# A change to a kernel

A Trainium2 kernel in raw Bass. Each change is traced through the code before it is run; then its result is given, and at the end why.

## The inputs

From the reference program:

~~~python
D_MODEL = 1024
BATCH = 1
SEQ = 128
DEPTH = 1
DEC_BATCH = 1
DEC_SEQ = 256
PAST_LEN = 128
GRID_W = 64
EPS = 1e-6
GLA_HEADS = 4
GLA_DK = 64
GLA_DV = 128
GLA_GATE_RANK = 16
GLA_GATE_NORM = 16.0
GLA_CHUNK = 32
GLA_KEY_W = GLA_HEADS * GLA_DK
GLA_VAL_W = GLA_HEADS * GLA_DV
MLA_HEADS = 4
Q_LORA = 256
KV_LORA = 128
NOPE_DIM = 64
ROPE_DIM = 32
V_DIM = 128
QK_DIM = NOPE_DIM + ROPE_DIM
MLA_OUT_W = MLA_HEADS * V_DIM
ROPE_THETA = 10000.0
ATTN_BLOCK = 128
MIX_W = GLA_VAL_W + MLA_OUT_W
IN_WIDTHS = (GLA_KEY_W, GLA_KEY_W, GLA_VAL_W, GLA_VAL_W, GLA_GATE_RANK, GLA_GATE_RANK, Q_LORA, KV_LORA, ROPE_DIM)
D_IN = sum(IN_WIDTHS)
N_EXPERTS = 64
TOP_K = 8
N_GROUPS = 8
TOPK_GROUPS = 4
D_EXPERT = 256
ROUTED_SCALE = 2.5
MOE_BLOCK = 128
kernel_name = 'hybrid_gla_mla_moe_diffusion_step'
~~~

The reference program's inputs, by name, type and shape:

~~~text
x_prompt: float32 [1, 128, 1024]
x_sample: float32 [1, 256, 1024]
c: float32 [1, 1024]
state_gla_fwd: float32 [1, 1, 4, 64, 128]
state_gla_bwd: float32 [1, 1, 4, 64, 128]
cache_mla_ckv: float32 [1, 1, 128, 128]
cache_mla_krope: float32 [1, 1, 128, 32]
c_ctx: float32 [1024]
w_ada: float32 [1, 1024, 6144]
b_ada: float32 [1, 6144]
g_norm1: float32 [1, 1024]
g_norm2: float32 [1, 1024]
w_in: float32 [1, 1024, 1984]
w_gk_fwd: float32 [1, 16, 256]
b_gk_fwd: float32 [1, 256]
w_gk_bwd: float32 [1, 16, 256]
b_gk_bwd: float32 [1, 256]
g_gla_out: float32 [1, 128]
g_q_lora: float32 [1, 256]
w_uq: float32 [1, 256, 384]
g_kv_lora: float32 [1, 128]
w_ukv: float32 [1, 128, 768]
g_qk_q: float32 [1, 96]
g_qk_k: float32 [1, 96]
w_out: float32 [1, 1024, 1024]
w_router: float32 [1, 1024, 64]
b_router: float32 [1, 64]
w_exp_gate: float32 [1, 64, 1024, 256]
w_exp_up: float32 [1, 64, 1024, 256]
w_exp_down: float32 [1, 64, 256, 1024]
w_sh_gate: float32 [1, 1024, 256]
w_sh_up: float32 [1, 1024, 256]
w_sh_down: float32 [1, 256, 1024]
~~~

## The kernel

This version passes the check below. Parts that the changes do not touch are left out, as marked.

~~~python
from contextlib import ExitStack
import numpy as np
import concourse.bass as bass
from concourse import mybir
F32 = mybir.dt.float32
F32R = mybir.dt.float32r
BF16 = mybir.dt.bfloat16
I32 = mybir.dt.int32
ALU = mybir.AluOpType
ACT = mybir.ActivationFunctionType
AX = mybir.AxisListType
P = 128
D = 1024
NC = D // P
NT = 3
TOK = NT * P
# ... lines 17 to 27 left out
QTR = 32
QPU = P // QTR
PAIR = 2 * P
WIDE = 13
PINNED = (0, 1)
FREE = NE - len(PINNED)
# ... lines 34 to 36 left out
UNITS = NUNIT + 2
NJOB = NE + NOVER
QMAIN, QOVER = NMAIN * QPU, 2 * NOVER
GCOL = 2 * QPU + 2
def shape_constants():
    i = np.arange(P)
    ident = np.eye(P, dtype=np.float32)
    before = (i[:, None] <= i[None, :]).astype(np.float32)
    after = (i[:, None] >= i[None, :]).astype(np.float32)
    strict = (i[:, None] < i[None, :]).astype(np.float32)
    half = ROPE // 4
    freq = THETA ** (-np.arange(half, dtype=np.float32) / half)
    pos = np.arange(2 * P)
    ang = np.stack([(pos // GRID_W)[:, None] * freq, (pos % GRID_W)[:, None] * freq], 1)
# ... lines 51 to 54 left out
    spread = np.arange(PAIR) % 4 * 8 + np.arange(PAIR) // 4 % 8
    slot = np.broadcast_to(spread.astype(np.float32), (P, PAIR))
    earlier = np.broadcast_to((np.arange(NG)[None, :] < np.arange(NG)[:, None]).reshape(1, NG * NG), (P, NG * NG))
    over = np.broadcast_to(np.arange(NOVER).astype(np.float32), (P, NOVER))
    percol = np.arange(P)[:, None]
    last = 2 * NE * TOK
    key = -np.arange(NE).astype(np.float32)
    key[list(PINNED)] = -last * np.arange(1, len(PINNED) + 1)
    minus = np.broadcast_to(key, (P, NE))
    slots = np.where(np.isin(i, PINNED), SLOT + QTR, SLOT)[:, None]
    unit, quarter = np.arange(NMAIN)[:, None], np.arange(QPU)[None, :]
# ... lines 66 to 72 left out
    qoff = np.broadcast_to(QTR * np.concatenate([within, (np.arange(QOVER) % 2)[None]], 1), (P, QMAIN + QOVER))
# ... lines 74 to 76 left out
    mine = (i[:, None] // QTR == (np.arange(2 * QPU) % QPU)[None, :]).astype(np.float32)
    number = TOK - i[:, None] - P * np.arange(NT)[None, :]
    return np.ascontiguousarray(np.concatenate(
        [ident, before, after, strict, c, s, slot, earlier, np.ones((P, P)), token, mine, number,
         over, percol, minus, rankof, qoff, step, four, slots], 1).astype(np.float32))
CW = {}
_o = 0
for _n, _w in (("ident", P), ("before", P), ("after", P), ("strict", P), ("cos", 2 * ROPE), ("sin", 2 * ROPE),
               ("slot", PAIR), ("earlier", NG * NG), ("ones", P), ("token", TOK), ("mine", 2 * QPU), ("number", NT),
               ("over", NOVER), ("percol", 1), ("minus", NE), ("rankof", QMAIN), ("qoff", QMAIN + QOVER),
# ... lines 87 to 91 left out
LATE = ("token", "mine", "number", "over", "percol", "minus", "rankof", "qoff", "step", "four", "slots")
# ... lines 93 to 103 left out
def build(nc, A, O):
    ctx = ExitStack()
    with ctx:
        base = (nc.sbuf_base + 63) // 64 * 64
        def at(name, off, shape, dt=F32):
            return nc.alloc_sbuf_tensor_at(name, shape, dt, offset=base + int(off * KB))
# ... lines 110 to 162 left out
        slotrow = keep[:, 3 * P:3 * P + PAIR]
# ... lines 164 to 206 left out
        ps = ctx.enter_context(nc.psum_tensor("ps", [P, 8, 512], F32))
        names = ("warm_zero consts_in x_in cols_in w_mla_in w_qk_in w_v_in w_g_in w_u_in cache_in state_in brow_in bank0_zero modrow_zero "
                 "w_out_in silu_ready mod1_sb modT_done xn_ready h_ready xT_done xT_sb proj_done proj_sb "
                 "ada1_used misc_done misc_sb misc_act rn_in rn_ln rn_out cqn_ready ckv_ready gate_e gate_l gate_d "
# ... lines 211 to 213 left out
        S = {n: sem(n) for n in names}
# ... lines 215 to 226 left out
        slot_row = at("slot_row", 9, [P, 2], I32)
# ... lines 228 to 235 left out
        posq = at("posq", 5.5, [P, NT, UNITS * QPU])
        jobs = at("jobs", 9.5, [1, NJOB + 3], I32)
        gmov = at("gmov", 182, [P, NT, UNITS, GCOL], F32R)
# ... lines 239 to 243 left out
        xs = at("xs", 62, [P, NC, PAIR])
        ys = at("ys", 70, [P, 2, D], F32R)
        yscaled = at("yscaled", 70, [P, 2, D])
        pick = at("pick", 190, [P, NT, PAIR], F32R)
        place = at("place", 193, [P, 2, TOK], F32R)
        first_pick = at("first_pick", 193, [P, NT, P], F32R)
# ... lines 250 to 256 left out
        def lc(n):
            return late[:, LCW[n][0]:LCW[n][0] + LCW[n][1]]
        token, mine, number = lc("token"), lc("mine"), lc("number")
# ... lines 260 to 272 left out
            return a
        score, select, weight, picked = (rtile(NT, NE) for _ in range(4))
        top2 = rtile(NT * NG, 8)
        gscore, grank, gmask = rtile(NT, NG), rtile(NT, NG), rtile(NT, NG)
        gcmp, gcmp2 = rtile(NT, NG, NG), rtile(NT, NG, NG)
        top8 = rtile(NT, 8)
        wsum = rtile(NT)
        posp = rtile(NT, NE)
        ncol = rtile(2)
        rank, wide, narrow, cap, excess, ntile, base, end, pcount = (rtile(1) for _ in range(9))
        kcmp, ownm = rtile(NE), rtile(QMAIN)
        cmpc = rtile(TOK // SLOT)
        owner, owner2, offs = rtile(NOVER), rtile(NOVER), rtile(NOVER)
        poT, gaT = rtile(NT, P), rtile(NT, P)
        pcmp = rtile(NOVER // 4)
        slots = sm(4)
        gtok, gslot = slots[:, 0:2], slots[:, 2:4]
        next_slots = sm(4)
        gtmp = sm(2, 2 * QPU)
        maskb = rtb[:, 0:3 * NE].rearrange("p (t e) -> p t e", e=NE)
        strictb, onesb = rtb[:, 3 * NE:3 * NE + P], rtb[:, 3 * NE + P:3 * NE + 2 * P]
        slotsb, countb = rtb[:, 3 * NE + 2 * P:4 * NE + 2 * P], rtb[:, 4 * NE + 2 * P:]
        ss3, v3, r3, t3 = sm(NT), sm(NT), sm(NT), sm(NT)
        ssa, va = sm(1), sm(1)
# ... lines 297 to 303 stand in the diff
        gu_in = [sem(f"gu_in{k}") for k in range(2)]
        dn_in = [sem(f"dn_in{k}") for k in range(2)]
        block = ctx.enter_context(nc.Block())
        lat = [(0, 0), (1, 1), (1, 2)]
        misc = (["lrT"] + [f"z{k}" for k in range(4)] + ["ckvT", "cqT0", "cqT1"]
                + [f"kv{t}{n}" for t in range(4) for n in range(2)] + [f"qm{t}" for t in range(NT)]
                + [f"keyT{h}" for h in range(MH)] + [f"qryT{h}" for h in range(MH)]
                + ["A00", "A01", "kendT0", "kendT1", "U0", "U1", "p0T", "o0"] + [f"p1T{h}" for h in range(MH)]
                + ["pv0", "A10", "A11", "pv1", "o1", "mT00"] + [f"p2T{h}" for h in range(MH)]
                + ["A20", "A21", "pv2", "mT10", "o2", "mT20"]
                + ["pos", "key", "tabR", "tabP", "tabG", "tabJ", "tabK", "start"])
        misc_no = {n: k for k, n in enumerate(misc)}
        act_misc = ("kendT0", "kendT1", "U0", "U1", "p0T", "p1T0", "p1T1", "p1T2", "p1T3")
        act_no = {n: k + 1 for k, n in enumerate(act_misc)}
        freed_no, freed_all = {}, 0
        for n in misc:
            freed_all += n not in act_misc
            freed_no[n] = freed_all
        proj = ([f"mla{t}" for t in range(NT)] + [f"qk{k}" for k in range(4)] + [f"v{t}" for t in range(NT)]
                + ["g0", "g1", "s0"] + [f"s1{h}" for h in range(MH)] + ["g2"] + [f"s2{h}" for h in range(MH)])
        proj_no = {n: k for k, n in enumerate(proj)}
        wo = [f"wo{t}{n}" for t in range(NT) for n in range(2)] + [f"sg{t}" for t in range(NT)]
        wo_no = {n: k for k, n in enumerate(wo)}
        hr = [f"{n}{t}{x}" for t in range(NT) for n, x in (("h", 0), ("h", 1), ("r", ""))] \
# ... lines 328 to 330 left out
        PARTS = [slice(0, 2), slice(2, 4), slice(4, NC)]
# ... lines 332 to 351 left out
        def _(sp):
# ... lines 353 to 360 left out
            low, high = slice(0, NC // 2), slice(NC // 2, NC)
# ... lines 362 to 442 left out
            sp.dma_start(raw_dn[0][0][:], down_of(PINNED[0])).then_inc(dn_in[0], 16)
            for t in range(NT):
                if t == 2:
                    sp.wait_ge(S["wo_done"], wo_no["wo21"] + 1)
                    load_gu(0, PINNED)
                    sp.dma_start(raw_dn[0][1][:], down_of(PINNED[1])).then_inc(dn_in[0], 16)
# ... lines 449 to 462 left out
            for half in range(2):
                experts = experts_of(half + 2)
                if half:
                    sp.wait_ge(S["up_done"], 2)
                    load_gu(1, experts)
                else:
                    for k, part in enumerate(PARTS):
                        if k < len(PARTS) - 1:
                            sp.wait_ge(S["up_part"], k + 1)
                        else:
                            sp.wait_ge(S["up_done"], 1)
# ... lines 474 to 478 left out
            def next_weights(p):
                for half in range(2):
                    u = 2 * p + half
                    experts = experts_of(u + 2)
                    sp.wait_ge(S["up_done"], u + 1)
# ... lines 484 to 499 left out
        def _(pe):
            def mm(out, l, r, first, last):
                return nc.tensor.matmul(out, l, r, start=first, stop=last)
            def open_misc(n):
                k = misc_no[n]
                if k >= 3:
                    if misc[k - 3] in act_misc:
                        pe.wait_ge(S["misc_act"], act_misc.index(misc[k - 3]) + 1)
                    else:
                        pe.wait_ge(S["misc_sb"], freed_no[misc[k - 3]])
# ... lines 510 to 611 left out
            for k in range(4):
# ... lines 613 to 621 left out
                if k == 1:
                    pe.wait_ge(S["misc_sb"], freed_no["lrT"])
# ... lines 624 to 646 left out
            pe.wait_ge(S["misc_sb"], freed_no["ckvT"])
# ... lines 648 to 652 left out
            pe.wait_ge(S["misc_sb"], freed_no["cqT1"])
# ... lines 654 to 679 left out
            pe.wait_ge(S["misc_sb"], freed_no["qryT3"])
# ... lines 681 to 688 left out
            def gla_scores(t):
                o = [open_misc(f"A{t}{par}") for par in range(2)]
                last = [None, None]
                for hh in range(2):
                    for d in range(2):
                        for par in range(2):
                            r = slice(par * GDK, (par + 1) * GDK)
# ... lines 696 to 719 left out
            def prob_v(t):
                if t == 1:
                    pe.wait_ge(S["misc_act"], act_no["p1T3"])
                else:
                    pe.wait_ge(S["misc_sb"], freed_no["p2T3"])
# ... lines 725 to 774 left out
            def out_half(t, n, cs=range(NC)):
                k = wo_no[f"wo{t}{n}"]
                if cs[0] == 0:
                    pe.wait_ge(S["misc_sb"], freed_no[f"pv{t}"])
# ... lines 779 to 785 left out
                for c in cs:
                    if c == 4:
                        pe.wait_ge(S["misc_sb"], freed_no[f"mT{t}0"])
# ... lines 789 to 814 left out
            def shared_up(t, cs=range(NC)):
                if cs[0] == 0:
                    pe.wait_ge(S["shgu_in"], 32)
                    pe.wait_ge(S["wo_sb"], wo_no[f"sg{t}"] - 2)
                o = wbank(f"sg{t}")
                for c in cs:
                    last = mm(o, h2T[:, c, t * P:(t + 1) * P], w_shgu[:, :, c, :], c == 0, c == NC - 1)
                if cs[-1] == NC - 1:
                    last.then_inc(S["wo_done"], 1)
# ... lines 824 to 840 left out
            prob_v(1)
            scores(2)
            gla_out(1)
            mixed_t(0)
            pe.wait_ge(S["w_out_in"], 16)
            out_half(0, 0)
            prob_t(2, range(3))
            out_half(0, 1, range(1))
            prob_t(2, (3,))
            out_half(0, 1, range(1, 2))
            gla_scores(2)
            out_half(0, 1, range(2, NC))
            prob_v(2)
            mixed_t(1)
            gla_out(2)
            out_half(1, 0)
            mixed_t(2)
            out_half(1, 1, range(6))
            h2_t(0)
            out_half(1, 1, range(6, NC))
            router(0)
            out_half(2, 0, range(6))
            h2_t(1)
            out_half(2, 0, range(6, NC))
# ... lines 865 to 873 stand in the diff
                for k in range(first == 0, 2) if isinstance(first, int) else range(2):
                    for t in range(NT):
                        g = gmov[:, t, first + k, :] if isinstance(first, int) else gmov[:, t, bass.ds(first + k, 1), :].rearrange("p a b -> p (a b)")
                        last = mm(ps[:, bank, PAIR + k * GCOL:PAIR + (k + 1) * GCOL], pick[:, t, k * P:(k + 1) * P], g, t == 0, t == NT - 1)
                last.then_inc(S["gates_done"], 1)
            pe.wait_ge(S["mask_ready"], 1)
            pe.wait_ge(S["late_in"], 16)
            o = open_misc("pos")
            for t in range(NT):
                for b in range(t + 1):
                    last = mm(o[:, t * NE:(t + 1) * NE], strictb if b == t else onesb, maskb[:, b, :], b == 0, b == t)
            last.then_inc(S["misc_done"], 1)
            o = open_misc("key")
            for t in range(NT):
                mm(o[0:NE, 0:NE], slotsb, maskb[:, t, :], t == 0, False)
            mm(o[0:NE, 0:NE], ones[0:1, 0:NE], lc("minus")[0:1], False, True)
# ... lines 890 to 900 stand in the diff
                if n == "tabG":
                    pe.wait_ge(S["weight_ready"], NT)
# ... lines 903 to 912 stand in the diff
            for n, z in (("tabJ", poT), ("tabK", gaT)):
                o = open_misc(n)
                for t in range(NT):
                    last = mm(o[:, t * QMAIN:(t + 1) * QMAIN], z[0:NE, t, :], ownm[0:NE], True, True)
                last.then_inc(S["misc_done"], 1)
            pe.wait_ge(S["cnt_sb"], 1)
            o = open_misc("start")
            mm(o[0:NE, 0:1], strict[0:NE, 0:NE], ntile[0:NE], True, True).then_inc(S["misc_done"], 1)
            shared_up(2, range(3, NC))
            pe.wait_ge(S["pick_ready"], 1)
            pe.wait_ge(S["hr_sb"], hr_no["sa0"] + 1)
            gate_slots(0, 1)
            shared_turn(1)
            def over_tables():
                pe.wait_ge(S["owner_ready"], 1)
                o = open_rest("overR")
                mm(o[0:1, 0:NOVER], lc("percol")[0:NE], owner[0:NE], True, True)
                mm(o[0:1, NOVER:NOVER + 1], ntile[0:NE], ones[0:NE, 0:1], True, True).then_inc(S["rest_done"], 1)
                halves = owner[0:NE].unsqueeze(2).to_broadcast([NE, NOVER, 2])
                o = open_rest("overJ")
                for t in range(NT):
                    w = o[:, t * QOVER:(t + 1) * QOVER].rearrange("p (j h) -> p j h", h=2)
                    mm(w, poT[0:NE, t, :], halves, True, False)
                    last = mm(w, ones[0:NE], offs[0:NE].unsqueeze(2).to_broadcast([NE, NOVER, 2]), False, True)
# ... lines 937 to 942 left out
            def tokens_t(half, n, first=False):
                bank = 2 if first and n else 4 + 2 * half + n
                for c in range(4):
                    last = nc.tensor.transpose(ps[:, bank, c * P:(c + 1) * P], xg[:, half, 4 * n + c::NC], ident)
                last.then_inc(S["xt_done"], 1)
            def columns(wide):
                return ((0, 32, 0), (32, 64, 0), (64, 96, 0 if wide else 1), (96, P, 1))
            def up(p, half, wide):
                u = 2 * p + half
                pe.wait_ge(gu_in[half], 32 * p + 32)
                pe.wait_ge(S["gated"], u + 1)
                for c in range(NC):
                    if c == 0:
                        pe.wait_ge(S["xs_act"], 2 * p + half + 1)
                    if c == 4:
                        pe.wait_ge(S["xs_dve"], 2 * p + half + 1)
                    for a, b, j in columns(wide):
                        last = mm(ps[a:b, 0, :], xs[:, c, half * P + a:half * P + b], raw_gu[half][j][:, c, :], c == 0, c == NC - 1)
                    if isinstance(p, int) and half == 0 and c in (1, 3):
                        last.then_inc(S["up_part"], 1)
                last.then_inc(S["up_done"], 1)
            def turn(p, half, more):
                u = 2 * p + half
                pe.wait_ge(S["gated"], u + 2)
                pe.wait_ge(S["ast_ready"], u + 1)
                if more:
                    pe.wait_ge(S["next_ready"], p + 2)
# ... lines 970 to 982 left out
            def scatter(p, half, ks, rest_rows=0):
                i = 2 * p + half
                pe.wait_ge(S["place_ready"], i + 1)
# ... lines 986 to 988 left out
                for k in ks:
                    if half or k > 3:
                        pe.wait_ge(S["acc_done"], 6 * i + k - 3)
                    elif k == 2:
                        pe.wait_ge(S["xs_act"], 2 * p + 2)
                    elif k == 3:
                        pe.wait_ge(S["xs_dve"], 2 * p + 2)
                    t, n = k // 2, k % 2
                    for z in range(2):
                        last = mm(ps[:, 4 + (6 * half + k) % 4, :], place[:, 1 - half, t * P:(t + 1) * P],
                                  ys[:, z, n * 512:(n + 1) * 512], z == 0, z == 1)
                    last.then_inc(S["scat_done"], 1)
            def scaled(k, unit, opens):
                n, t = last_order[k]
                h = slice(n * 512, (n + 1) * 512)
                if opens:
                    mm(ps[:, last_bank[k], :], place[:, unit, t * P:(t + 1) * P], yhigh[:, min(t, 1), h], True, False)
                    return mm(ps[:, last_bank[k], :], place[:, unit, t * P:(t + 1) * P], ylow[:, min(t, 1), h], False, False)
                return mm(ps[:, last_bank[k], :], place[:, unit, t * P:(t + 1) * P].bitcast(F32), yscaled[:, min(t, 1), h], False, True)
            pe.sem_inc(S["turned"], 1)
            pe.sem_inc(S["y_done"], 2)
            pe.sem_inc(S["scat_done"], 6)
            pe.wait_ge(S["wo_sb"], wo_no["sg1"] + 1)
# ... lines 1012 to 1017 stand in the diff
            shared_turn(2)
            turn(0, 0, False)
            pe.wait_ge(S["misc_sb"], freed_all)
            pe.wait_ge(xg_in[1], 16)
            for n in range(2):
                tokens_t(1, n)
            pe.wait_ge(S["pick_ready"], 2)
            pe.wait_ge(S["ast_ready"], 2)
            gate_slots(2)
            pe.wait_ge(S["hr_sb"], len(hr))
            down(0, 0, False)
            up(0, 1, True)
            scatter(0, 1, range(3))
            turn(0, 1, True)
            scatter(0, 1, range(3, 6))
            for half in range(2):
                pe.wait_ge(xg_in[half], 32)
                for n in range(2):
                    pe.wait_ge(S["acc_done"], 9 + 2 * half + n)
                    tokens_t(half, n)
            def slots_ahead(p):
                pe.wait_ge(S["pick_ready"], p + 3)
                pe.wait_ge(S["ast_ready"], 2 * p + 3)
# ... lines 1041 to 1062 left out
            def tokens_copied(p):
                pe.wait_ge(S["xs_act"], 2 * p + 2)
                pe.wait_ge(S["xs_dve"], 2 * p + 2)
# ... lines 1066 to 1086 left out
            with pe.Fori(final, n_pairs) as p:
# ... lines 1088 to 1093 left out
                pe.wait_ge(S["place_ready"], 2 * p + 2)
# ... lines 1095 to 1103 left out
                pe.wait_ge(S["place_ready"], 2 * p + 3)
# ... lines 1105 to 1108 left out
        def _(act):
            chain = [0]
            def own(i):
                chain[0] += 1
                i.then_inc(S["act_chain"], 1)
                act.wait_ge(S["act_chain"], chain[0])
# ... lines 1115 to 1139 left out
            for t in range(NT):
                act.wait_ge(S["proj_done"], proj_no[f"mla{t}"] + 1)
                nc.scalar.copy(lrM[:, t], pbank(f"mla{t}")[:, 0:32].unsqueeze(1).to_broadcast([P, 4, 32])).then_inc(S["lr_sb"], 1)
# ... lines 1143 to 1151 left out
            act.wait_ge(S["misc_sb"], freed_no["z3"])
# ... lines 1153 to 1207 left out
            def norm2(t):
# ... lines 1209 to 1211 left out
                h = slice(512 if t == 2 else 0, D)
# ... lines 1213 to 1251 left out
            def silu(p, half):
                u = 2 * p + half
                act.wait_ge(S["up_done"], u + 1)
                act.wait_ge(S["gated"], u + 1)
                nc.scalar.activation(sil[:], ps[:, 0, 0:DE], ACT.Silu).then_inc(S["silu_done"], 1)
# ... lines 1257 to 1267 left out
            def tokens(p, half):
                act.wait_ge(S["xt_done"], 4 * p + 2 * half + 1)
                nc.scalar.copy(xs[:, 0:4, half * P:(half + 1) * P], ps[:, 4 + 2 * half, :].rearrange("p (c s) -> p c s", c=4))\
                    .then_inc(S["xs_act"], 1)
            act.sem_inc(S["ast_ready"], 1)
            tokens(0, 0)
# ... lines 1274 to 1276 left out
            tokens(0, 1)
# ... lines 1278 to 1280 left out
            act.wait_ge(S["up_done"], 2)
            tokens(1, 0)
            tokens(1, 1)
            high_y(0, 1)
            def pair(p):
# ... lines 1286 to 1290 left out
                act.wait_ge(S["up_done"], 2 * p + 2)
                tokens(p + 1, 0)
                tokens(p + 1, 1)
# ... lines 1294 to 1310 left out
        def _(dve):
            V = nc.vector
            chain = [0]
            def own(i):
                chain[0] += 1
                i.then_inc(S["dve_chain"], 1)
                dve.wait_ge(S["dve_chain"], chain[0])
# ... lines 1318 to 1328 left out
            def freed(i):
                i.then_inc(S["misc_sb"], 1)
# ... lines 1331 to 1350 left out
            own(V.tensor_reduce(ss1[:, 1:2], xsq[:], AX.X, ALU.add))
# ... lines 1352 to 1357 left out
            for h in range(2):
# ... lines 1359 to 1363 left out
                for j in range(2):
                    i = V.tensor_tensor(modc[:, j * NC + a:j * NC + b].rearrange("p (q m) s -> p q m s", m=2), turned[:, j],
                                        bcol[:, j, a:b].rearrange("p (q m) -> p q m", m=2).unsqueeze(3).to_broadcast([P, 2, 2, 2]), ALU.add)
                own(i)
                own(V.scalar_tensor_tensor(scale1[:, a:b], modc[:, NC + a:NC + b, :], 1.0, g1col[:, a:b].unsqueeze(2).to_broadcast([P, 4, 2]),
# ... lines 1369 to 1402 left out
            own(V.scalar_tensor_tensor(decay_m[:], decay_m[:], 0.0, decay_p[:], ALU.min, ALU.subtract))
# ... lines 1404 to 1411 left out
            V.tensor_copy(gsm[:, 2, :].unsqueeze(2), seg_p[:, :, P - 1:P]).then_inc(S["gate_e"], 1)
            dve.wait_ge(S["gate_e"], 1)
            own(V.tensor_tensor(seg_p[:, 6:12, :], seg_m[:, 6:12, :], seg_p[:, 6:12, :], ALU.subtract))
            mid = P // 2 - 1
            V.tensor_copy(gsm[:, 0, 0:6].unsqueeze(2), seg_p[:, 0:6, mid:mid + 1])
            V.tensor_tensor(gsm[:, 0, 6:12].unsqueeze(2), seg_p[:, 6:12, mid:mid + 1], gsm[:, 2, 6:12].unsqueeze(2), ALU.add)
            V.tensor_tensor(gsm[:, 1, 0:6].unsqueeze(2), seg_p[:, 0:6, P - 1:P], seg_p[:, 0:6, mid:mid + 1], ALU.subtract)
            V.tensor_scalar(gsm[:, 1, 6:12].unsqueeze(2), seg_p[:, 6:12, mid:mid + 1], -1.0, None, ALU.mult)
            V.tensor_tensor(seg_m, seg_p, seg_p[:, :, mid:mid + 1].to_broadcast([P, 12, P]), ALU.subtract)\
# ... lines 1421 to 1435 left out
            def qk_norm(z, n, ss, v, t, r, gain, first):
# ... lines 1437 to 1439 left out
                own(V.tensor_reduce(ss.rearrange("p t h -> p (t h)"), q, AX.X, ALU.add))
# ... lines 1441 to 1444 left out
                own(V.tensor_tensor(w, w, r.rearrange("p t h -> p (t h)").unsqueeze(2).to_broadcast([P, n * MH, QK]), ALU.mult))
                own(V.tensor_tensor(w, w, gain.unsqueeze(1).to_broadcast([P, n * MH, QK]), ALU.mult))
                for k in range(2):
                    rot = z[:, 1 + k, :, NOPE:]
                    c = tc("cos")[:, k * ROPE:(k + 1) * ROPE].unsqueeze(1).to_broadcast([P, MH, ROPE])
# ... lines 1450 to 1455 left out
                    for half in range(2):
                        last = V.tensor_tensor(b4[:, :, :, half, :], r4[:, :, :, 1 - half, :],
                                               s[:, :, half, :].unsqueeze(1).to_broadcast([P, MH, 2, ROPE // 4]), ALU.mult)
# ... lines 1459 to 1482 left out
            for d in range(2):
                near = 1 if d == 0 else 2
                for b in range(2):
                    for hh in range(2):
                        r = slice(hh * GDK, (hh + 1) * GDK)
# ... lines 1488 to 1490 left out
            V.tensor_reduce(nmax[:, 0, :], pbank("s0").rearrange("p (h k) -> p h k", h=MH), AX.X, ALU.max, negate=True)\
                .then_inc(S["max_ready"], 1)
            def maxima(t, heads=range(MH)):
                for h in heads:
                    dve.wait_ge(S["proj_done"], proj_no[f"s{t}{h}"] + 1)
                    V.tensor_reduce(nmax[:, t, h:h + 1], pbank(f"s{t}{h}", TOK), AX.X, ALU.max, negate=True)\
                        .then_inc(S["max_ready"], 1)
            def gla_masks(t):
# ... lines 1499 to 1501 left out
                for par in range(2):
                    i = take(f"A{t}{par}").rearrange("p (a d j) -> p a d j", a=2, d=2)
                    masks = tconst[:, TCW["before"][0]:TCW["before"][0] + 2 * P].rearrange("p (d j) -> p d j", d=2)
                    freed(V.tensor_tensor(attn[:, par], i, masks.unsqueeze(1).to_broadcast([P, 2, 2, P]), ALU.mult))
# ... lines 1506 to 1513 left out
            def prob_scale(t, heads=range(MH)):
# ... lines 1515 to 1517 left out
                if t == 0:
                    V.tensor_tensor(prob0[:], prob0[:], rden[:, 0, :].unsqueeze(2).to_broadcast([P, MH, P]), ALU.mult)\
# ... lines 1520 to 1526 left out
            def mix_a(t):
                dve.wait_ge(S["misc_sb"], freed_no[f"o{t}"])
                own(V.tensor_tensor(osq[:], mixed[:, t, 0:512], mixed[:, t, 0:512], ALU.mult))
                own(V.tensor_reduce(sso[:, t, :], osq[:].rearrange("p (h w) -> p h w", h=GH), AX.X, ALU.add))
                V.tensor_scalar(vo[:, t], sso[:, t], 1.0 / GDV, EPS, ALU.mult, ALU.add).then_inc(S["rn_in"], 1)
            def mix_b(t):
# ... lines 1533 to 1535 left out
                own(V.tensor_tensor(og, og, ro[:, t, :].unsqueeze(2).to_broadcast([P, GH, GDV]), ALU.mult))
# ... lines 1537 to 1547 left out
            def far_state(d):
                near, far = (1, 2) if d == 0 else (2, 1)
                for b in range(2):
                    own(V.scalar_tensor_tensor(state1[:, 2 + d, b, :], state0[:, d, b, :], g(2, d, b, near), state1[:, 2 + d, b, :],
                                               ALU.mult, ALU.add))
                    for hh in range(2):
                        r = slice(hh * GDK, (hh + 1) * GDK)
# ... lines 1555 to 1578 left out
            def residual(t, ns=range(2)):
                s = min(t, 1)
                for n in ns:
                    h = slice(n * 512, (n + 1) * 512)
# ... lines 1583 to 1621 left out
            def route(a, b):
# ... lines 1623 to 1626 left out
                own(V.tensor_tensor(select[:, a:b], score[:, a:b], row("b_router").unsqueeze(1).to_broadcast([P, n, NE]), ALU.add))
# ... lines 1628 to 1630 left out
                g = slice(a * NG, b * NG)
                gs = gscore.rearrange("p t g -> p (t g)")[:, g]
                own(V.tensor_tensor(gs.unsqueeze(2), top2[:, g, 0:1], top2[:, g, 1:2], ALU.add))
                other = gscore[:, a:b].unsqueeze(2).to_broadcast([P, n, NG, NG])
                self_ = gscore[:, a:b].unsqueeze(3).to_broadcast([P, n, NG, NG])
                V.tensor_tensor(gcmp[:, a:b], other, self_, ALU.is_gt)
                own(V.tensor_tensor(gcmp2[:, a:b], other, self_, ALU.is_equal))
                tie = gcmp2[:, a:b].rearrange("p t g h -> p t (g h)")
                own(V.tensor_tensor(tie, tie, tc("earlier").unsqueeze(1).to_broadcast([P, n, NG * NG]), ALU.mult))
                own(V.tensor_tensor(gcmp[:, a:b], gcmp[:, a:b], gcmp2[:, a:b], ALU.add))
                gr = grank.rearrange("p t g -> p (t g)")[:, g]
                own(V.tensor_reduce(gr, gcmp[:, a:b].rearrange("p t g h -> p (t g) h"), AX.X, ALU.add))
                gm = gmask.rearrange("p t g -> p (t g)")[:, g]
                own(V.tensor_scalar(gm, gr, float(TOPG), 1.0, ALU.is_lt, ALU.subtract))
                s3 = select[:, a:b].rearrange("p t (g e) -> p (t g) e", e=8)
                own(V.scalar_tensor_tensor(s3, gm.unsqueeze(2).to_broadcast([P, n * NG, 8]), 1e30, s3, ALU.mult, ALU.add))
# ... lines 1647 to 1658 left out
            def weights(a, b):
                n = b - a
                if b == NT:
                    dve.wait_ge(S["mask_ready"], 1)
                own(V.tensor_tensor(weight[:, a:b], score[:, a:b], picked[:, a:b], ALU.mult))
                own(V.tensor_reduce(wsum[:, a:b], weight[:, a:b], AX.X, ALU.add))
                own(V.reciprocal(wsum[:, a:b], wsum[:, a:b]))
                V.scalar_tensor_tensor(weight[:, a:b], weight[:, a:b], SCALE_OUT,
                                       wsum[:, a:b].unsqueeze(2).to_broadcast([P, n, NE]), ALU.mult, ALU.mult).then_inc(S["weight_ready"], 1)
            norm2(1)
            V.tensor_copy(strictb, strict)
            V.tensor_copy(onesb, ones)
            V.tensor_scalar(slotsb, ones[:, 0:NE], float(NE), None, ALU.mult)
            V.memset(countb[:, 0:1], float(NE))
            V.memset(countb[:, 1:2], 1.0)
            route(0, 1)
            weights(0, 1)
            residual(2, (0,))
            route(1, 2)
            residual(2, (1,))
            norm2(2)
            weights(1, 2)
            dve.wait_ge(S["hr_done"], hr_no["h21"] + 1)
            V.tensor_copy(h2T[:, 4:8, 2 * P:3 * P], hbank("h21").rearrange("p (c j) -> p c j", c=4)).then_inc(S["h21_taken"], 1)
            dve.wait_ge(S["late_in"], 16)
            V.memset(gmov[:, :, 0:NUNIT, 2 * QPU + 1:].bitcast(F32), 0.0)
            V.tensor_copy(gmov[:, :, 0:NUNIT, 2 * QPU:2 * QPU + 1], number.unsqueeze(2).unsqueeze(3).to_broadcast([P, NT, NUNIT, 1]))
            route(2, NT)
            def shared_act(t):
                dve.wait_ge(S["sh_sil_ready"], t + 1)
                V.tensor_tensor(sh_a[t][:], wbank(f"sg{t}")[:, DE:], sh_sil[:], ALU.mult).then_inc(S["wo_sb"], 1)
                dve.wait_ge(S["wo_sb"], wo_no[f"sg{t}"] + 1)
# ... lines 1691 to 1729 stand in the diff
            V.tensor_scalar(wide[0:NE], rank[0:NE], float(WIDE), float(QTR), ALU.is_lt, ALU.mult)
            own(V.tensor_scalar(narrow[0:NE], rank[0:NE], float(FREE - WIDE), float(QTR), ALU.is_ge, ALU.mult))
            own(V.scalar_tensor_tensor(cap[0:NE], wide[0:NE], lc("slots")[0:NE], narrow[0:NE], ALU.add, ALU.subtract))
            own(V.tensor_tensor(excess[0:NE], ncol[0:NE, 1:2], cap[0:NE], ALU.subtract))
            own(V.tensor_scalar(cmpc[0:NE], lc("step")[0:NE], excess[0:NE], None, ALU.is_lt))
            V.tensor_reduce(ntile[0:NE], cmpc[0:NE], AX.X, ALU.add).then_inc(S["cnt_sb"], 1)
            dve.wait_ge(S["cnt_sb"], 1)
            shared_act(1)
            i = take("tabJ")
            freed(V.scalar_tensor_tensor(posq[:, :, QPU:QMAIN], i[:, 0:NT * QMAIN].rearrange("p (t j) -> p t j", t=NT)[:, :, QPU:], -1.0,
                                         off[:, :, QPU:QMAIN].to_broadcast([P, NT, QMAIN - QPU]), ALU.add, ALU.subtract))
            def gates(i, a, b):
                i = i[:, 0:NT * (b - a) * QPU].rearrange("p (t u j) -> p t u j", t=NT, j=QPU)
                if a == 0:
                    a, i = 1, i[:, :, 1:]
                own(V.tensor_copy(gmov[:, :, a:b, 0:QPU], i))
                return V.tensor_tensor(gmov[:, :, a:b, QPU:2 * QPU], i, gmov[:].bitcast(F32)[:, :, a:b, 0:QPU], ALU.subtract)
            freed(gates(take("tabK"), 0, NMAIN))
            def picks(p):
                cols_ = posq[:, :, bass.ds(p * 2 * QPU, 2 * QPU)] if not isinstance(p, int) else posq[:, :, p * 2 * QPU:(p + 1) * 2 * QPU]
                V.tensor_tensor(pick[:].rearrange("p t (j s) -> p t j s", s=QTR),
                                slotrow.rearrange("p (j s) -> p j s", s=QTR).unsqueeze(1).to_broadcast([P, NT, 2 * QPU, QTR]),
                                cols_.unsqueeze(3).to_broadcast([P, NT, 2 * QPU, QTR]), ALU.is_equal).then_inc(S["pick_ready"], 1)
            def gate_slots(p, bank=3):
                dve.wait_ge(S["gates_done"], p + 1)
                o = ps[:, bank, PAIR:PAIR + 2 * GCOL].rearrange("p (k g) -> p k g", k=2)
                V.tensor_scalar(slot_row[:].unsqueeze(2), o[:, :, 2 * QPU:2 * QPU + 1], -1.0, float(TOK), ALU.mult, ALU.add).then_inc(S["row_ready"], 1)
                V.tensor_copy(next_slots[:, 0:2].unsqueeze(2), o[:, :, 2 * QPU:2 * QPU + 1])
                V.tensor_tensor(gtmp, o[:, :, 0:2 * QPU], mine.unsqueeze(1).to_broadcast([P, 2, 2 * QPU]), ALU.mult).then_inc(S["gtmp_ready"], 1)
                dve.wait_ge(S["gtmp_ready"], p + 1)
                V.tensor_reduce(next_slots[:, 2:4], gtmp, AX.X, ALU.add).then_inc(S["next_ready"], 1)
            dve.wait_ge(S["misc_sb"], freed_no["tabK"])
            V.tensor_tensor(pick[:, :, P:].rearrange("p t (j s) -> p t j s", s=QTR),
                            slotrow[:, P:].rearrange("p (j s) -> p j s", s=QTR).unsqueeze(1).to_broadcast([P, NT, QPU, QTR]),
                            posq[:, :, QPU:2 * QPU].unsqueeze(3).to_broadcast([P, NT, QPU, QTR]), ALU.is_equal).then_inc(S["pick_ready"], 1)
            dve.wait_ge(S["gates_done"], 1)
            o = ps[:, 1, PAIR + GCOL:PAIR + 2 * GCOL]
            V.tensor_scalar(slot_row[:, 1:2], o[:, 2 * QPU:2 * QPU + 1], -1.0, float(TOK), ALU.mult, ALU.add).then_inc(S["row_ready"], 1)
# ... lines 1768 to 1775 stand in the diff
            ov = lc("over")[0:NE]
            own(V.tensor_tensor(end[0:NE], base[0:NE], ntile[0:NE], ALU.add))
            own(V.tensor_scalar(owner[0:NE], ov, base[0:NE], None, ALU.is_ge))
            own(V.tensor_scalar(owner2[0:NE], ov, end[0:NE], None, ALU.is_lt))
            own(V.tensor_tensor(owner[0:NE], owner[0:NE], owner2[0:NE], ALU.mult))
            own(V.tensor_scalar(offs[0:NE], ov, base[0:NE], -float(SLOT), ALU.subtract, ALU.mult))
            V.scalar_tensor_tensor(offs[0:NE], offs[0:NE], cap[0:NE], owner[0:NE], ALU.subtract, ALU.mult).then_inc(S["owner_ready"], 1)
            def take_slots(p):
                dve.wait_ge(S["next_ready"], p + 1)
                V.tensor_copy(slots, next_slots).then_inc(S["slots_done"], 1)
# ... lines 1786 to 1794 stand in the diff
                dve.wait_ge(S["silu_done"], u + 1)
                dve.wait_ge(S["turned"], u + 1)
                V.scalar_tensor_tensor(act_a[:], ps[:, 0, DE:2 * DE], gslot[:, half:half + 1], sil[:], ALU.mult, ALU.mult)\
# ... lines 1798 to 1804 stand in the diff
            dve.sem_inc(S["acc_done"], 6)
            gated(0, 0)
            def low_y(p, half):
                u = 2 * p + half
                for n in range(2):
                    dve.wait_ge(S["yh_done"], 2 * u + n + 1)
                    h = slice(n * 512, (n + 1) * 512)
                    V.tensor_tensor(ys[:, 1, h], ps[:, 1 + n, :], ys[:].bitcast(F32)[:, 0, h], ALU.subtract).then_inc(S["yl_done"], 1)
            def add_scattered(p, half):
                i = 2 * p + half
                for k in range(6):
                    dve.wait_ge(S["scat_done"], 6 * i + k + 1)
                    a = acc[:, k // 2, k % 2 * 512:(k % 2 + 1) * 512]
                    V.tensor_tensor(a, a, ps[:, 4 + (6 * half + k) % 4, :], ALU.add).then_inc(S["acc_done"], 1)
            picks(1)
            tokens(0, 1)
            gate_slots(1)
            picks(2)
            places(1)
            low_y(0, 0)
            gated(0, 1)
            dve.wait_ge(S["hr_sb"], len(hr))
            dve.wait_ge(S["h2_out"], 16 * NT)
            for k in range(6):
                dve.wait_ge(S["scat_done"], 6 + k + 1)
                V.tensor_copy(acc[:, k // 2, k % 2 * 512:(k % 2 + 1) * 512], ps[:, 4 + (6 + k) % 4, :]).then_inc(S["acc_done"], 1)
            dve.wait_ge(S["up_done"], 2)
            tokens(1, 0)
            tokens(1, 1)
# ... lines 1834 to 1837 left out
            def scaled_y(p, half):
                u = 2 * p + half
                dve.wait_ge(S["scat_done"], 6 * u + 6)
                for n in range(2):
                    dve.wait_ge(S["y_done"], 2 * u + n + 3)
                    h = slice(n * 512, (n + 1) * 512)
# ... lines 1844 to 1852 left out
                if half == 0:
                    for k, (n, s) in enumerate(scale_order):
                        h = slice(n * 512, (n + 1) * 512)
                        dve.wait_ge(S["high_sb"], k + 1)
                        V.tensor_tensor(ylow[:, s, h], yscaled[:, s, h], yhigh[:].bitcast(F32)[:, s, h], ALU.subtract).then_inc(S["low_sb"], 1)
# ... lines 1858 to 1860 left out
            def pair(p, more=True):
                picks(p + 2)
                gated(p, 0)
# ... lines 1864 to 1866 left out
                gated(p, 1)
                add_scattered(p, 1)
                dve.wait_ge(S["up_done"], 2 * p + 2)
                tokens(p + 1, 0)
                tokens(p + 1, 1)
# ... lines 1872 to 1885 left out
            taken(V.tensor_scalar(pcmp[0:1], lc("four")[0:1], i[0:1, NOVER:NOVER + 1], None, ALU.is_lt))
            dve.wait_ge(S["rest_taken"], 1)
            own(V.tensor_reduce(pcount[0:1], pcmp[0:1], AX.X, ALU.add))
            own(V.tensor_scalar(jobs[0:1, NJOB:NJOB + 1], pcount[0:1], float(NMAIN // 2), None, ALU.add))
            own(V.tensor_scalar(jobs[0:1, NJOB + 1:NJOB + 2], pcount[0:1], float(NMAIN // 2 - 1), None, ALU.add))
            own(V.tensor_scalar(jobs[0:1, NJOB + 2:NJOB + 3], pcount[0:1], float(NMAIN // 2 - 2), None, ALU.add))
            i = take_rest("overJ")
            V.memset(posq[:, :, QMAIN + QOVER:], -1.0)
            taken(V.scalar_tensor_tensor(posq[:, :, QMAIN:QMAIN + QOVER], i[:, 0:NT * QOVER].rearrange("p (t j) -> p t j", t=NT), -1.0,
                                         off[:, :, QMAIN:].to_broadcast([P, NT, QOVER]), ALU.add, ALU.subtract))
            V.memset(gmov[:, :, NUNIT:, :].bitcast(F32), 0.0)
# ... lines 1897 to 1916 left out
            with dve.Fori(final, n_pairs) as p:
                gated(p, 0)
# ... lines 1919 to 1925 left out
                gated(p, 1)
# ... lines 1927 to 1929 left out
                for k, (n, t) in enumerate(last_order):
                    dve.wait_ge(S["scat_done"], 12 * p + 13 + k)
                    h = slice(n * 512, (n + 1) * 512)
                    V.tensor_tensor(x1[:, t, h], x1[:, t, h], ps[:, last_bank[k], :], ALU.add).then_inc(S["y_ready"], 1)
        @block.gpsimd
        def _(pool):
# ... lines 1936 to 1945 left out
            for t in range(4):
                i = G.tensor_copy(key[:, t, :, NOPE:], krope[:, t, :].unsqueeze(1).to_broadcast([P, MH, ROPE]))
# ... lines 1948 to 1952 left out
            def gain(t):
                gw = g_sb[:, t, :].rearrange("p (h w) -> p h w", h=GH)
                G.tensor_tensor(gw, gw, row("g_gla_out").unsqueeze(1).to_broadcast([P, GH, GDV]), ALU.mult)\
# ... lines 1956 to 1959 left out
            for t in range(NT):
                pool.wait_ge(S["misc_sb"], freed_no[f"A{t}1"])
# ... lines 1962 to 1964 left out
            def gather(p):
                pool.wait_ge(S["row_ready"], p + 1)
                pool.sem_inc(S["row_taken"], 1)
                for half in range(2):
                    G.indirect_dma_start(xg[:, half], None, h2_dram, bass.IndirectOffsetOnAxis(ap=slot_row[:, half:half + 1], axis=0),
# ... lines 1970 to 1975 left out
            pool.wait_ge(S["first_row"], 1)
            G.indirect_dma_start(xg[:, 0], None, h2_dram, bass.IndirectOffsetOnAxis(ap=slot_row[:, 0:1], axis=0),
# ... lines 1978 to 1981 left out
            G.indirect_dma_start(xg[:, 1], None, h2_dram, bass.IndirectOffsetOnAxis(ap=slot_row[:, 1:2], axis=0),
                                 bounds_check=TOK - 1, oob_is_err=False).then_inc(xg_in[1], 16)
            with pool.Fori(0, SPLIT) as p:
                pool.wait_ge(S["xt_done"], 4 * p + 4)
# ... lines 1986 to 1988 left out
            with pool.Fori(SPLIT, final) as p:
                pool.wait_ge(S["xt_done"], 4 * p + 4)
# ... lines 1991 to 2031 left out
~~~

## The check

Each version is built for the chip and then run in the instruction-level simulator with its race detector on. The run must end, and the outputs must be finite and agree with the reference within bounds. A version can fail by a data race, a semaphore race, a deadlock, NaN or inf, wrong values, a read of memory that it has not written, or a refusal by the build. The simulator fills memory that was never written with NaN and refuses most reads of bytes that still belong to an earlier tile. The race detector takes semaphore waits and drains, with what follows from them, as order. Queue order serves between TensorE's matmuls and transposes, except in the row-tile case below; on another engine it does not order a compute instruction's write after an earlier compute instruction's read, whatever the distance. It also counts as data races, when nothing orders them, two engines on one PSUM bank and 32-partition quadrant, reads included; two matmuls from different row tiles of one tiling mode into one bank and quadrant; and two Pool instructions in which different Q7 cores both read or both write the same 16 partitions, the cores being counted from each operand's start partition. A wait on an engine's compute instruction covers its earlier compute instructions. Most reads of SBUF or PSUM bytes last written under another tensor's name are refused, padding included.

## Change 1, to the kernel above

~~~diff
--- before.py
+++ after.py
@@ -297,7 +297,7 @@
         names2 = ("x1_in w_router_in shgu_in shd_in late_in x1_ready sq_done h2_ready "
                  "score_ready mask_ready cnt_sb ownm_ready owner_ready jobs_ready tables_ready sh_sil_ready sh_a_ready "
                  "begun weight_ready h21_taken x1_half sq_half xm_ready h2_out row_ready row_taken xt_done next_ready rest_done rest_taken gt2_in scaled_sb high_sb low_sb z_ready y_ready y_out "
-                 "first_pick first_gates first_row pick_ready gtmp_ready xs_act xs_dve gates_done slots_done place_ready up_done silu_done gated "
+                 "first_pick first_rows first_gmov first_gates first_row pick_ready gtmp_ready xs_act xs_dve gates_done slots_done place_ready up_done silu_done gated "
                  "up_part gu_part turned ast_ready y_done yh_done yl_done scat_done acc_done").split()
         S.update({n: sem(n) for n in names2})
         xg_in = [sem(f"xg_in{k}") for k in range(2)]
@@ -865,9 +865,9 @@
             out_half(2, 1, range(2))
             router(1)
             out_half(2, 1, range(2, NC))
-            shared_up(0, range(6))
+            shared_up(0, range(7))
             h2_t(2)
-            shared_up(0, range(6, NC))
+            shared_up(0, (7,))
             router(2)
             shared_up(1, range(6))
             def gate_slots(first, bank=3):
@@ -890,11 +890,16 @@
             for t in range(NT):
                 mm(o[0:NE, NE:NE + 2], maskb[:, t, :], countb, t == 0, False)
             mm(o[0:NE, NE:NE + 2], lc("minus")[0:1], ident[0:1, 0:2], False, True).then_inc(S["misc_done"], 1)
-            shared_up(1, range(6, NC))
+            shared_up(1, (6,))
+            pe.wait_ge(S["first_pick"], 1)
+            for t in range(NT):
+                last = mm(ps[:, 1, PAIR + 2 * QPU:PAIR + GCOL], first_pick[:, t, :], gmov[:, t, 0, 2 * QPU:], t == 0, t == NT - 1)
+            last.then_inc(S["first_rows"], 1)
             pe.wait_ge(S["ownm_ready"], 1)
             o = open_misc("tabR")
             mm(o[0:1, 0:NE].rearrange("p (u j) -> p u j", j=2), lc("percol")[0:NE],
                ownm[0:NE].rearrange("e (u q) -> e u q", q=QPU)[:, :, 0::QPU - 1], True, True).then_inc(S["misc_done"], 1)
+            shared_up(1, (7,))
             pe.wait_ge(S["misc_sb"], freed_no["pos"])
             for n, z in (("tabP", posp), ("tabG", weight)):
                 o = open_misc(n)
@@ -903,10 +908,6 @@
                 for t in range(NT):
                     last = nc.tensor.transpose(o[0:NE, t * P:(t + 1) * P], z[:, t, :], ident)
                 last.then_inc(S["misc_done"], 1)
-            pe.wait_ge(S["first_pick"], 1)
-            for t in range(NT):
-                last = mm(ps[:, 1, PAIR:PAIR + GCOL], first_pick[:, t, :], gmov[:, t, 0, :], t == 0, t == NT - 1)
-            last.then_inc(S["first_gates"], 1)
             shared_up(2, range(3))
             shared_turn(0)
             pe.wait_ge(S["misc_sb"], freed_no["tabG"])
@@ -1012,6 +1013,10 @@
             pe.wait_ge(xg_in[0], 16)
             for n in range(2):
                 tokens_t(0, n, True)
+            pe.wait_ge(S["first_gmov"], 1)
+            for t in range(NT):
+                last = mm(ps[:, 1, PAIR:PAIR + 2 * QPU], first_pick[:, t, :], gmov[:, t, 0, 0:2 * QPU], t == 0, t == NT - 1)
+            last.then_inc(S["first_gates"], 1)
             pe.wait_ge(S["hr_sb"], hr_no["sa1"] + 1)
             up(0, 0, False)
             pe.wait_ge(S["next_ready"], 1)
@@ -1691,39 +1696,38 @@
                 dve.sem_inc(S["sh_a_ready"], 1)
             i = take("pos")
             freed(V.scalar_tensor_tensor(posp, i[:, 0:NT * NE].rearrange("p (t e) -> p t e", t=NT), 1.0, picked, ALU.add, ALU.mult))
+            dve.wait_ge(S["misc_sb"], freed_no["pos"])
+            off = lc("qoff").unsqueeze(1)
+            for e in PINNED:
+                quarters = slice(e * QPU // 2, (e + 1) * QPU // 2)
+                last = V.scalar_tensor_tensor(posq[:, :, quarters], posp[:, :, e:e + 1].to_broadcast([P, NT, QPU // 2]), -1.0,
+                                              off[:, :, quarters].to_broadcast([P, NT, QPU // 2]), ALU.add, ALU.subtract)
+            own(last)
+            V.tensor_tensor(first_pick[:].rearrange("p t (j s) -> p t j s", s=QTR),
+                            slotrow[:, 0:P].rearrange("p (j s) -> p j s", s=QTR).unsqueeze(1).to_broadcast([P, NT, QPU, QTR]),
+                            posq[:, :, 0:QPU].unsqueeze(3).to_broadcast([P, NT, QPU, QTR]), ALU.is_equal).then_inc(S["first_pick"], 1)
             i = take("key")
             own(V.tensor_copy(ncol[0:NE], i[0:NE, NE:NE + 2]))
             freed(V.tensor_scalar(kcmp[0:NE], i[0:NE, 0:NE], ncol[0:NE, 0:1], None, ALU.is_gt))
             dve.wait_ge(S["misc_sb"], freed_no["key"])
             own(V.tensor_reduce(rank[0:NE], kcmp[0:NE], AX.X, ALU.add))
             V.tensor_scalar(ownm[0:NE], lc("rankof")[0:NE], rank[0:NE], None, ALU.is_equal).then_inc(S["ownm_ready"], 1)
-            weights(2, NT)
+            dve.wait_ge(S["first_rows"], 1)
+            o = ps[:, 1, PAIR:PAIR + GCOL]
+            V.tensor_scalar(slot_row[:, 0:1], o[:, 2 * QPU:2 * QPU + 1], -1.0, float(TOK), ALU.mult, ALU.add).then_inc(S["first_row"], 1)
+            V.tensor_copy(next_slots[:, 0:1], o[:, 2 * QPU:2 * QPU + 1])
             i = take("tabR")
             freed(V.tensor_copy(jobs[0:1, 0:NE], i[0:1, 0:NE]))
             dve.wait_ge(S["misc_sb"], freed_no["tabR"])
             dve.sem_inc(S["jobs_ready"], 1)
-            off = lc("qoff").unsqueeze(1)
+            weights(2, NT)
             dve.wait_ge(S["weight_ready"], NT)
             pinned_gate = weight[:, :, 0:2].unsqueeze(3).to_broadcast([P, NT, 2, QPU // 2])
             high_, low_ = (gmov[:, :, 0, k * QPU:(k + 1) * QPU].rearrange("p t (e q) -> p t e q", e=2) for k in range(2))
-            V.tensor_copy(high_, pinned_gate)
-            for e in PINNED:
-                quarters = slice(e * QPU // 2, (e + 1) * QPU // 2)
-                last = V.scalar_tensor_tensor(posq[:, :, quarters], posp[:, :, e:e + 1].to_broadcast([P, NT, QPU // 2]), -1.0,
-                                              off[:, :, quarters].to_broadcast([P, NT, QPU // 2]), ALU.add, ALU.subtract)
-            own(last)
-            V.tensor_tensor(low_, pinned_gate, high_.bitcast(F32), ALU.subtract)
-            V.tensor_tensor(first_pick[:].rearrange("p t (j s) -> p t j s", s=QTR),
-                            slotrow[:, 0:P].rearrange("p (j s) -> p j s", s=QTR).unsqueeze(1).to_broadcast([P, NT, QPU, QTR]),
-                            posq[:, :, 0:QPU].unsqueeze(3).to_broadcast([P, NT, QPU, QTR]), ALU.is_equal).then_inc(S["first_pick"], 1)
+            own(V.tensor_copy(high_, pinned_gate))
+            V.tensor_tensor(low_, pinned_gate, high_.bitcast(F32), ALU.subtract).then_inc(S["first_gmov"], 1)
             i = take("tabP")
             freed(V.tensor_copy(poT[0:NE].rearrange("p t j -> p (t j)"), i[0:NE, 0:TOK]))
-            dve.wait_ge(S["first_gates"], 1)
-            o = ps[:, 1, PAIR:PAIR + GCOL]
-            V.tensor_scalar(slot_row[:, 0:1], o[:, 2 * QPU:2 * QPU + 1], -1.0, float(TOK), ALU.mult, ALU.add).then_inc(S["first_row"], 1)
-            V.tensor_copy(next_slots[:, 0:1], o[:, 2 * QPU:2 * QPU + 1])
-            own(V.tensor_tensor(gtmp[:, 0, :], o[:, 0:2 * QPU], mine, ALU.mult))
-            V.tensor_reduce(next_slots[:, 2:3], gtmp[:, 0, :], AX.X, ALU.add)
             i = take("tabG")
             freed(V.tensor_copy(gaT[0:NE].rearrange("p t j -> p (t j)"), i[0:NE, 0:TOK]))
             shared_act(0)
@@ -1768,8 +1772,13 @@
             V.tensor_copy(next_slots[:, 1:2], o[:, 2 * QPU:2 * QPU + 1])
             V.tensor_tensor(gtmp[:, 1, :], o[:, 0:2 * QPU], mine, ALU.mult).then_inc(S["gtmp_ready"], 1)
             dve.wait_ge(S["gtmp_ready"], 1)
-            V.tensor_reduce(next_slots[:, 3:4], gtmp[:, 1, :], AX.X, ALU.add).then_inc(S["next_ready"], 1)
+            V.tensor_reduce(next_slots[:, 3:4], gtmp[:, 1, :], AX.X, ALU.add)
+            dve.wait_ge(S["xt_done"], 2)
+            V.tensor_copy(xs[:, 4:8, 0:P], ps[:, 2, :].rearrange("p (c s) -> p c s", c=4)).then_inc(S["xs_dve"], 1)
             shared_act(2)
+            dve.wait_ge(S["first_gates"], 1)
+            own(V.tensor_tensor(gtmp[:, 0, :], ps[:, 1, PAIR:PAIR + 2 * QPU], mine, ALU.mult))
+            V.tensor_reduce(next_slots[:, 2:3], gtmp[:, 0, :], AX.X, ALU.add).then_inc(S["next_ready"], 1)
             i = take("start")
             freed(V.tensor_copy(base[0:NE], i[0:NE, 0:1]))
             dve.wait_ge(S["misc_sb"], freed_no["start"])
@@ -1786,9 +1795,9 @@
                 dve.wait_ge(S["slots_done"], p + 1)
             def places(k):
                 V.tensor_scalar(place[:, k, :], token, gtok[:, k:k + 1], None, ALU.is_equal).then_inc(S["place_ready"], 1)
-            def tokens(p, half, bank=None):
+            def tokens(p, half):
                 dve.wait_ge(S["xt_done"], 4 * p + 2 * half + 2)
-                V.tensor_copy(xs[:, 4:8, half * P:(half + 1) * P], ps[:, bank or 5 + 2 * half, :].rearrange("p (c s) -> p c s", c=4))\
+                V.tensor_copy(xs[:, 4:8, half * P:(half + 1) * P], ps[:, 5 + 2 * half, :].rearrange("p (c s) -> p c s", c=4))\
                     .then_inc(S["xs_dve"], 1)
             def gated(p, half):
                 u = 2 * p + half
@@ -1798,7 +1807,6 @@
                     .then_inc(S["gated"], 1)
             dve.sem_inc(S["gated"], 1)
             take_slots(0)
-            tokens(0, 0, 2)
             dve.sem_inc(S["place_ready"], 1)
             places(0)
             dve.sem_inc(S["yl_done"], 2)
~~~

### Trace

1. The diff, hunk by hunk.
- Hunk 1: new semaphores `first_rows`, `first_gmov`.
- Hunk 2 (TensorE): `shared_up(0)` is split 7+1 instead of 6+2.
- Hunk 3 (TensorE): `shared_up(1)` is split into `(6,)` and `(7,)`. A new group writes `ps[:, 1, 264:266]` after `first_pick` and raises `first_rows`.
- Hunk 4: the old group into `ps[:, 1, 256:266]` and its `first_pick` wait are removed.
- Hunk 5: a new late group writes `ps[:, 1, 256:264]` after `first_gmov` and raises `first_gates`.
- Hunk 6 (VectorE): `posq[:, :, 0:4]`, `first_pick`, `slot_row[:, 0:1]` and `next_slots[:, 0:1]` move earlier. `weights(2, NT)` moves later, and `low_` raises `first_gmov`.
- Hunk 7: `next_ready` moves to the unit-0 reduce. The bank-2 copy into `xs` moves up.
- Hunks 8 and 9: the `bank` argument and the call `tokens(0, 0, 2)` go.

2. Constants. QPU = 128 // 32 = 4, PAIR = 256, GCOL = 10. The early group has 2 output columns, 264:266, with `gmov[:, t, 0, 8:10]` as the moving operand. The late group has 8 columns, 256:264. Both operands are F32R slices of the tensors used before, at 4-byte multiples, with even widths, inside one bank.

3. `shared_up` splits. `cs[0] == 0` fires only in the first part and `cs[-1] == NC - 1` only in `(7,)`, so `wo_done` rises once per tile, in order. The sg1 group now stays open across the early group and tabR. A `start=True` into the same bank would clear its written-bits, as the Trainium skill's PSUM page states. The definition of `wbank` is left out. The passing code writes bank 1 before `shared_act(0)` reads sg0, and `gate_slots(0, 1)` writes bank 1 before the wait on `wo_sb >= wo_no["sg1"] + 1`. This points to bank 1 lying outside the `wbank` ring, but the printed lines cannot settle it. tabR uses a misc bank, and the pos and key groups already sit inside the open sg1 group.

4. Early operands on VectorE. `posp` is written by `freed(...)`, then `dve.wait_ge(S["misc_sb"], freed_no["pos"])` precedes its read. `off` comes from `late`, covered by `dve.wait_ge(S["late_in"], 16)`. `own(last)` covers both `posq` writes before the `is_equal`. `gmov[:, :, 0, 8:10]` is written by the memset and the copy of `number` ahead of `route(2, NT)`, and TensorE's wait on `first_pick` covers those earlier VectorE instructions. `first_pick` shares offset 193 with `place`. The write `places(0)` follows `take_slots(0)`, which waits on `next_ready >= 1`, now raised after `first_gates`. So the late group has finished reading `first_pick` before `place` overwrites it. The earlier user of offset 193 is left out.

5. Deadlock, early part. VectorE: take pos, `first_pick`, take key, `ownm_ready`, wait `first_rows`, take tabR. TensorE: pos, key, wait `first_pick`, `first_rows`, wait `ownm_ready`, tabR, tabP, then tabG behind `weight_ready >= 3`. VectorE raises that in `weights(2, NT)` after taking tabR, with no need of tabG. Every wait is met by an increment that comes earlier in the other stream.

6. Deadlock, late part. VectorE waits `xt_done >= 2` after `gates_done >= 1`. TensorE reaches `tokens_t(0, n, True)` after `wo_sb >= wo_no["sg1"] + 1` (from `shared_act(1)`, earlier on VectorE) and `xg_in[0] >= 16` (Pool, after `first_row`). `first_gmov` is raised long before. `up(0, 0)` needs `gated >= 1`, raised after the `first_gates` wait, and the late group precedes `up`. `next_ready >= 1` follows. The chain has no cycle.

7. Bank 1, first half. The early group completes, and VectorE reads column 264 twice after `first_rows`. `gate_slots(0, 1)`, a later TensorE write to the bank, is behind `pick_ready >= 1`, raised by a later VectorE instruction, which covers both reads. With `first == 0`, k runs over 1 only and writes columns 266:276. Previous users of bank 1 before the early group are left out. The `first_pick` wait covers all VectorE work up to that point.

8. Bank 1, second half. After `dve.wait_ge(S["gates_done"], 1)` VectorE reads `o = ps[:, 1, 266:276]` three times: into `slot_row[:, 1:2]` (`row_ready`), `next_slots[:, 1:2]`, and `gtmp[:, 1, :]` (`gtmp_ready`). The late group writes `ps[:, 1, 256:264]` on all 128 partitions. Is it ordered after those three reads? The columns are disjoint, but the Trainium skill's PSUM page warns that another address in the same bank and quadrant still collides.

9. The waits TensorE has passed before the late group, traced to their VectorE source:
- `pick_ready >= 1`: raised by the instruction just before the `gates_done` wait, so earlier than the reads.
- `wo_sb >= wo_no["sg1"] + 1`: `shared_act(1)`, earlier.
- `first_gmov >= 1`: the `low_` subtract, much earlier.
- `xg_in[0] >= 16`: Pool's first gather, issued after `first_row`, earlier. `row_ready` is not on its path in the printed lines, since `slot_row[:, 0:1]` is the index.
- `hr_sb >= hr_no["sa0"] + 1`: passed before `gate_slots(0, 1)`, so it cannot follow reads of that group's result.
- `hr_sb >= hr_no["sa1"] + 1`: stands after the late group.
- `shared_turn(1)`: its body is left out. Its printed source is `sh_a_ready` from `shared_act(1)`, earlier than the reads.

No printed wait follows from `row_ready`, `gtmp_ready` or the `xs_dve` copy. In the other direction, the three reads wait only on `gates_done`, not on `first_gates`. The TensorE write to bank 1 and the VectorE reads of bank 1 are therefore unordered both ways, and the detector counts this pair regardless of timing. In the old code the bank-1 write came before `gate_slots(0, 1)`, with no TensorE write to that bank in this window.

10. Remaining places. The bank-2 copy waits `xt_done >= 2`, reached by n = 0 (bank 4) and n = 1 (bank 2). `xs_dve` counts 1 here, then 2 from `tokens(0, 1)`, matching `up`'s `2p + half + 1`. The copy writes `xs` earlier than before, ahead of `shared_act(2)` and the start table. ScalarE's `tokens(0, 0)` already writes `xs[:, 0:4]` at `xt_done >= 1`, and the earlier user of offset 62 is left out. `next_slots[:, 3:4]` loses its increment, but the later `next_ready` instruction covers it, along with columns 0 to 2. `own(...)` orders `gtmp[:, 0]` before its reduce. The late group's `start=True` clears bits only, and columns 264:276 are not accumulated on again.

11. Weighing. Steps 5 and 6 show no hang, and the counts in steps 3 and 10 hold. The possible clash of bank 1 with the sg1 group is unconfirmed. The fault that follows from printed lines is the late group's write to `ps[:, 1, 256:264]` against VectorE's reads of `ps[:, 1, 266:276]`, a same-bank, same-quadrant pair with no ordering semaphore. Only a wait in omitted lines, such as inside `shared_turn` or in Pool's, could close it. The forecast is a data race on PSUM bank 1.

Verdict before the run: it fails with a data race (chance of passing: 22 in 100).

### Result

The version failed with a data race.

~~~text
PsumBankConflict: PSUM bank conflict (core 0): DVE READ(ps) and the earlier PE WRITE(ps) both use PSUM bank 1, partitions 0-31, and nothing orders them: the earlier instruction is PE instruction #655 and engine DVE is only synchronized with PE instructions through #642.
Prior Instruction I-1612 :  PE Matmult out=[dt.float32@ps_set+768:[[4096, 128], [1, 8]]] in=[dt.float32r@gmov_130_set+1240:[[1860, 128], [1, 8]], dt.float32r@first_pick_147_set+256:[[384, 128], [1, 128]]] start_tensor_calc=False stop_tensor_calc=True tile_size=(128, 128) tile_position=(0, 0)  update:S[first_gates]++1
Current Instruction I-4703 : DVE TensorScalarPtr wait:S[gates_done]>=1 out=[dt.int32@slot_row_115_set+1:[[2, 128], [1, 1]]] in=[dt.float32@ps_set+786:[[4096, 128], [1, 1]], -1, 384] op0=AluOpType.mult reverse0=False op1=AluOpType.add reverse1=False apply_transpose=False is_tensor_scalar_addr=False is_scalar_tensor_tensor=False is_tensor_tensor_scan=False negate_second_output=False  update:S[row_ready]++1
~~~

## Trying a fix

Steps 8 and 9 found this: PE #655 is the late group writing bank 1 from column 256 (`first_gates`), and the DVE read at ps+786 is column 274 into `slot_row[:, 1:2]`. TensorE must wait on the last of the three reads, which raises `gtmp_ready`.

~~~diff
--- before.py
+++ after.py
@@ -1015,4 +1015,5 @@
                 tokens_t(0, n, True)
             pe.wait_ge(S["first_gmov"], 1)
+            pe.wait_ge(S["gtmp_ready"], 1)
             for t in range(NT):
                 last = mm(ps[:, 1, PAIR:PAIR + 2 * QPU], first_pick[:, t, :], gmov[:, t, 0, 0:2 * QPU], t == 0, t == NT - 1)
~~~

The third read raises `gtmp_ready` to 1 and covers the other two, so the late write follows all three. VectorE needs only `gates_done` to get there, so no cycle arises. The next increment, in `gate_slots(1)`, waits for `gates_done` at 2, which TensorE raises after this wait. The remaining risk is the earlier `xs` copy over a left-out user of offset 62, or a left-out reader of bank 1. A pass is likely. Chance of passing: 85 in 100.

The patched version passed the check.

The run bears out the cause and clears the forecast's two doubts, offset 62 and bank 1's readers, in the simulator; the patched version was not run on a chip. The patch cures the fault: the write now really follows the three reads. It gives up only their possible overlap with the write, and keeps the change whole. The wait could also stand anywhere between `gate_slots(0, 1)` and the late group on TensorE.

## Why change 1 failed

The rule comes from the Trainium skill's PSUM page and agrees with the message: two engines on one bank and quadrant collide even at disjoint columns. In the passing kernel the write came before `gate_slots(0, 1)` in TensorE's stream, so VectorE's `gates_done` wait covered it.

On a chip an overlap raises `PSUM_COLLISION` and can return wrong read data, in the reported read a gather index; no chip run here shows whether the two overlap in time.

The trace in hindsight. Steps 8 and 9 decided it, and both hold.

Step 8 quotes the view 266:276; two of the three reads take column 274 only, the third 266:274.

The result settles step 11's doubt: no wait in the left-out `shared_turn` or Pool lines orders the pair. Steps 3, 4, 7 and 10 rested on left-out lines (`wbank`, earlier users of offsets 193 and 62 and of bank 1). The patched version keeps all those edits and passes, so the simulator finds no fault there. The trace named no firm second fault.

To carry over. When a matmul group is split or moved in TensorE's stream, list every VectorE or ScalarE access to the same PSUM bank and 32-partition quadrant in the new window, disjoint columns included. Find for each a semaphore that orders it before or after the moved write.
